# A change to a kernel

A Trainium2 kernel in Tile. Each change is traced through the code before it is run; then its result is given, and at the end why.

## The inputs

From the reference program:

~~~python
D_MODEL = 1024
BATCH = 1
SEQ = 512
DEPTH = 2
GRID_W = 64
CTX_LEN = 256
HEAD_DIM = 64
NA_HEADS = 6
NA_DIM = NA_HEADS * HEAD_DIM
NA_ROWS = 8
NA_COLS = 16
NA_QBLOCK = 16
NA_KSPAN = 32
HG_HEADS = 6
HG_DK = 64
HG_DV = 64
HG_DIM = HG_HEADS * HG_DV
HG_CHUNK = 64
CONV_DIM = 256
CONV_WIDTH = 3
MIX_DIM = NA_DIM + HG_DIM + CONV_DIM
N_EXPERTS = 16
EXPERT_DIM = 512
EC_CAPACITY_FACTOR = 2
ROPE_BASE = 10000.0
NORM_EPS = 1e-6
N_MOD = 6
N_A_LAYERS = DEPTH // 2
N_B_LAYERS = DEPTH - N_A_LAYERS
A_HEADS = D_MODEL // (2 * HEAD_DIM)
A_VDIM = 2 * HEAD_DIM
A_QK_WIDTH = A_HEADS * 2 * HEAD_DIM
A_V_WIDTH = A_HEADS * A_VDIM
B_HEADS = D_MODEL // HEAD_DIM
B_WIDTH = B_HEADS * HEAD_DIM
FFN_HIDDEN = 256 * ((8 * D_MODEL // 3 + 255) // 256)
BLOCK_Q = 128
NUM_BUCKETS = 32
MAX_DISTANCE = 128
N_MOD_2 = 9
EPS = 1e-6
_drawn_inputs = setup_inputs
def setup_inputs(seed=0):
    out = dict(first_inputs(seed))
    for name, value in second_inputs(seed + 1).items():
        if name != "x":
            out[name + "_2"] = value
    return out
def setup_inputs(seed=0):
    import zlib
    import numpy as np
    out = dict(_drawn_inputs(seed))
    spreads = {}
    factors = {'na_q_norm': 8.0,
     'na_k_norm': 8.0,
     'na_rpb': 6.395,
     'hg_norm': 3.269,
     'norm_g_2': 7.381,
     'a_lambda_2': 37.638,
     'a_subln_g_2': 25.517,
     'kv_ada_b_2': 7.976,
     'kv_norm_g_2': 8.0,
     'final_g_2': 8.079}
    for name, (base, spread) in spreads.items():
        noise = np.random.default_rng([zlib.crc32(name.encode()), seed]).standard_normal(out[name].shape)
        drawn = base * np.exp(spread * noise) if base else spread * noise
        out[name] = jnp.asarray(drawn.astype(out[name].dtype))
    for name, factor in factors.items():
        out[name] = (out[name] * factor).astype(out[name].dtype)
    return out
~~~

## The kernel

This version passes the check below. Parts that the changes do not touch are left out, as marked.

~~~python
import math
from contextlib import ExitStack
import numpy as np
import concourse.bass as bass
import concourse.tile as tile
from concourse import mybir
F32 = mybir.dt.float32
F32R = mybir.dt.float32r
I32 = mybir.dt.int32
BF16 = mybir.dt.bfloat16
AF = mybir.ActivationFunctionType
OP = mybir.AluOpType
AX = mybir.AxisListType
D, T, TC, KD = 1024, 512, 256, 8
HID, CHUNKS = 2816, (8, 7, 7)
NEG = -1.0e30
KSTART = (0, 8, 24, 32)
EPS = 1e-6
def vec_layout():
    off, n = {}, 0
    for name, w in (
        [(f"b_mod{l}", 48) for l in range(2)]
# ... lines 23 to 37 left out
VEC, NVEC = vec_layout()
class Net:
    def __init__(self, tc, es, a, out):
        self.tc, self.nc, self.es, self.a, self.out = tc, tc.nc, es, a, out
        self.n = 0
        self.background = []
        PS = bass.MemoryType.PSUM
        self.cp = es.enter_context(tc.tile_pool(name="cp", bufs=1))
        self.rp = es.enter_context(tc.tile_pool(name="rp", bufs=3))
        self.wp = es.enter_context(tc.tile_pool(name="wp", bufs=2))
        self.gp = es.enter_context(tc.tile_pool(name="gp", bufs=2))
        self.ps = es.enter_context(tc.tile_pool(name="ps", bufs=8, space=PS))
        self.sp = es.enter_context(tc.tile_pool(name="sp", bufs=4))
    def bank(self, shape=(128, 512)):
        return self.ps.tile(list(shape), F32, tag="b", name="b")
    def raw(self, src):
        n = src.free_size() if callable(src.free_size) else src.free_size
        t = self.rp.tile([128, 2048], F32, tag="raw", name="raw")
        self.nc.sync.dma_start(t[:, :n], src)
        return t[:, :n]
    def const(self, name, shape, src=None):
        t = self.cp.tile(list(shape), F32, name=name)
        if src is not None:
            self.nc.sync.dma_start(t, src)
        return t
    def small(self, w=8):
        return self.sp.tile([128, 16], F32, tag="small", name="small", bufs=24)[:, :w]
    def vec(self, name, i=0, w=1):
        o, _ = VEC[name]
        return self.vecs[:, o + i:o + i + w]
    def fill(self, n):
        while n > 0 and self.background:
            try:
                next(self.background[0])
                n -= 1
            except StopIteration:
                self.background.pop(0)
    def drain(self, gen):
        while gen in self.background:
            self.fill(1)
    def consts(self):
        nc, a = self.nc, self.a
        self.vecs = self.const("vecs", (128, NVEC), a["vecs"])
        self.ident = self.const("ident", (128, 128), a["ident"])
        self.causal = self.const("causal", (128, T), a["causal"])
        self.ones = self.cp.tile([128, 128], F32, name="ones")
        nc.vector.memset(self.ones, 1.0)
        self.eps = self.cp.tile([128, 1], F32, name="eps")
        nc.vector.memset(self.eps, EPS)
        self.junk = self.cp.tile([128, 1024], BF16, name="junk")
        self.mods, self.jobs2 = {}, {}
        self.halves = self.const("halves", (128, 2), a["halves"])
    def cond(self, name, cb):
        self.nc.sync.dma_start(cb, self.a[name].partition_broadcast(128) if False else bass.AP(
            tensor=self.a[name].tensor, offset=self.a[name].offset, ap=[[0, 128], [1, D]]))
        self.nc.scalar.activation(cb, cb, AF.Silu)
    def gemv(self, wT, tiles, targets):
        nc = self.nc
        for t in tiles:
            g = self.gp.tile([128, D], F32, tag="g", name="g")
            nc.gpsimd.dma_start(g, wT[t])
            for cb, dst, bias in targets:
                nc.vector.scalar_tensor_tensor(self.junk, g, 1.0, cb, op0=OP.mult, op1=OP.mult,
                                               accum_out=dst[:, t:t + 1])
                yield
        for cb, dst, bias in targets:
            lo, hi = tiles[0], tiles[-1] + 1
            nc.vector.tensor_add(dst[:, lo:hi], dst[:, lo:hi], bias[:, lo:hi])
        yield
    def split(self, src, nk):
        nc = self.nc
        hi = self.wp.tile([128, 8, 128], F32R, tag="wh", name="wh")
        lo = self.wp.tile([128, 8, 128], F32R, tag="wl", name="wl")
        h, l = hi[:, :nk], lo[:, :nk]
        nc.scalar.activation(h, src, AF.Copy)
        nc.vector.tensor_tensor(l, src, h.bitcast(F32), op=OP.subtract)
        return hi, lo
    def split_act(self, src, hi, lo):
        self.nc.scalar.activation(hi, src, AF.Copy)
        self.nc.vector.tensor_tensor(lo, src, hi.bitcast(F32), op=OP.subtract)
    def mm3(self, out, w, h, nk, k0=0):
        nc = self.nc
        (wh, wl), (hh, hl) = w, h
        for k in range(nk):
            nc.tensor.matmul(out, wh[:, k], hh[k0 + k], start=(k == 0), stop=False)
            nc.tensor.matmul(out, wh[:, k], hl[k0 + k], start=False, stop=False)
            nc.tensor.matmul(out, wl[:, k], hh[k0 + k], start=False, stop=(k == nk - 1))
    def sq_add(self, st, x, k):
        nc = self.nc
        n = x.shape[-1]
        if k == 0:
            st["acc"] = self.tp.tile([128, T], F32, tag="acc", name="acc", bufs=2)[:, :n]
            nc.scalar.activation(st["acc"], x, AF.Square)
        else:
            sq = self.tp.tile([128, T], F32, tag="t2", name="sq")[:, :n]
# ... lines 133 to 137 left out
    def newton(self, y, v):
        nc = self.nc
        w = v.shape[-1]
        nc.vector.tensor_scalar(y.bitcast(I32), v.bitcast(I32), -0.5, 1597463007.0, op0=OP.mult, op1=OP.add)
        t = self.small(w)
        for _ in range(3):
            nc.vector.tensor_mul(t, y, y)
            nc.vector.scalar_tensor_tensor(t, t, -0.5, v, op0=OP.mult, op1=OP.mult)
            nc.vector.scalar_tensor_tensor(y, t, 1.5, y, op0=OP.add, op1=OP.mult)
    def rstd(self, st):
        nc = self.nc
        n = st["acc"].shape[-1]
        nt = n // 128
        p = self.bank()
        for i in range(nt):
            nc.tensor.matmul(p[:, i:i + 1], st["acc"][:, i * 128:(i + 1) * 128], self.ones[:, 0:1],
                             start=(i == 0), stop=False, skip_group_check=True)
        for i in range(nt):
            nc.tensor.matmul(p[:, i:i + 1], st["last"][:, i * 128:(i + 1) * 128], self.ones[:, 0:1],
                             start=False, stop=(i == nt - 1), skip_group_check=True)
        v, y = self.small(nt), self.small(nt)
        nc.vector.tensor_scalar(v, p[:, :nt], 1.0 / D, EPS, op0=OP.mult, op1=OP.add)
        self.newton(y, v)
        r = self.bank()[:, :n]
        for i in range(nt):
            nc.tensor.transpose(r[:, i * 128:(i + 1) * 128], y[:, i:i + 1].to_broadcast([128, 128]), self.ident)
        return r
    def stats(self, x):
        st = {}
        for k in range(KD):
            self.sq_add(st, x[k], k)
        return st
    def normed(self, x, r, A, B, split=True):
        nc = self.nc
        n = x[0].shape[-1]
        tag = "s" if n == T else "c"
        hh, hl = [], []
        for k in range(KD):
            if split:
                d = self.tp.tile([128, T], F32, tag="t2", name="nt")[:, :n]
            else:
                d = self.bp.tile([128, n], F32, tag=tag, name="nh")
            nc.vector.tensor_mul(d, x[k], r)
            nc.vector.tensor_scalar(d, d, A[:, k:k + 1], B[:, k:k + 1], op0=OP.mult, op1=OP.add)
            if split:
                hi = self.bp.tile([128, n], F32R, tag=tag, name="hh")
                lo = self.bp.tile([128, n], F32R, tag=tag, name="hl")
                self.split_act(d, hi, lo)
                hh.append(hi)
                hl.append(lo)
            else:
                hh.append(d)
        return (hh, hl) if split else hh
    def mod_scale(self, w, sc):
        t = self.cp.tile([128, KD], F32, name=f"ms{self.n}")
        self.n += 1
        self.nc.vector.scalar_tensor_tensor(t, sc, 1.0, w, op0=OP.add, op1=OP.mult)
        return t
    def residual(self, x, k, p, gate, st):
        self.nc.vector.scalar_tensor_tensor(x[k], p, gate[:, k:k + 1], x[k], op0=OP.mult, op1=OP.add)
        if st is not None:
            self.sq_add(st, x[k], k)
    def ffn(self, i, h, gate, st):
        nc, x = self.nc, self.x
        w_in, w_out = self.a["ffn_in"][i], self.a["ffn_out"][i]
        f0, o0 = 0, 0
        for c, nf in enumerate(CHUNKS):
            hh, hl = [], []
            for f in range(f0, f0 + nf):
                r = self.raw(w_in[f]).rearrange("p (g k m) -> p g k m", g=2, k=8)
                w = [self.split(r[:, g], 8) for g in range(2)]
                p = []
# ... lines 210 to 213 left out
                s = self.tp.tile([128, T], F32, tag="t2", name="s")
                nc.scalar.activation(s, p[0], AF.Silu)
                nc.vector.tensor_mul(s, s, p[1])
                hi = self.ep.tile([128, T], F32R, tag="e", name="hi")
                lo = self.ep.tile([128, T], F32R, tag="e", name="lo")
# ... lines 219 to 234 left out
    def project(self, w, nf, h, evac):
        for f2 in range(nf // 2):
            r = self.raw(w[f2]).rearrange("p (e k m) -> p e k m", e=2, k=8)
            for e in range(2):
                ws = self.split(r[:, e], 8)
                b = self.bank()
                self.mm3(b, ws, h, 8)
                evac(2 * f2 + e, b)
            self.fill(self.rate)
    def block2(self, st):
        tc, nc, a, x = self.tc, self.nc, self.a, self.x
        if True:
            for l in range(2):
                m = self.mods["ada", l]
                self.drain(self.jobs2["ada", l])
                if l == 1:
                    self.drain(self.jobs2["kv"])
                    km = self.mods["kv"]
                    r = self.rstd(st)
                    h = self.normed(x, r, self.mod_scale(self.vec("kv_norm_g", 0, 8), km[:, 8:16]),
                                    km[:, 0:8])
                    self.shared_kv(h)
                else:
                    r = self.rstd(st)
                for j in range(3):
                    if j:
                        r = self.rstd(st)
                    sh, sc, g = (m[:, (3 * j + q) * 8:(3 * j + q + 1) * 8] for q in range(3))
                    A = self.mod_scale(self.vec(f"norm_g{l}{j}", 0, 8), sc)
                    h = self.normed(x, r, A, sh)
                    st = {}
                    if j != 1:
                        gt = self.cp.tile([128, KD], F32, name=f"gt{l}{j}")
                        nc.vector.tensor_scalar(gt, g, 0.5, None, op0=OP.mult)
                        self.ffn(2 * l + j // 2, h, gt, st)
                    elif l == 0:
                        self.diff_attention(h, g, st)
                    else:
                        self.forgetting(h, g, st)
            r = self.rstd(st)
            for k in range(KD):
                t = self.tp.tile([128, T], F32, tag="t2", name="ot")
                nc.vector.scalar_tensor_tensor(t, x[k], self.vec("final_g", k), r,
                                               op0=OP.mult, op1=OP.mult)
                nc.sync.dma_start(self.out[k], t)
    def transposed(self, dst, src, n, engine="act"):
        nc = self.nc
        p = self.bank()
        for j in range(n):
            nc.tensor.transpose(p[:, j * 128:(j + 1) * 128], src[:, j * 128:(j + 1) * 128], self.ident)
        pv = p[:, :n * 128].rearrange("p (j m) -> p j m", m=128)
        if engine == "act":
            nc.scalar.activation(dst, pv, AF.Copy)
        else:
            nc.vector.tensor_copy(dst, pv)
    def transposed2(self, src):
        nc = self.nc
        p = self.bank()
        for j in range(4):
            nc.tensor.transpose(p[:, j * 128:(j + 1) * 128], src[:, j * 128:(j + 1) * 128], self.ident)
        out = []
        for u in range(2):
            t = self.bp.tile([128, 2, 128], F32, tag="c", name="vt")
            nc.scalar.activation(t, p[:, 256 * u:256 * u + 256].rearrange("p (j m) -> p j m", m=128), AF.Copy)
            out.append(t)
        return out
    def toeplitz(self):
        nc, tc, a = self.nc, self.tc, self.a
        tb = self.small(8)[:32]
        nc.sync.dma_start(tb, a["rel_bias"])
        for lo, hi in ((0, 512), (512, 640)):
            n = hi - lo
            oh = self.tp.tile([32, T], F32, tag="t2", name="oh")[:, :n]
            nc.sync.dma_start(oh, a["buckets"][:, lo:hi])
            row = self.tp.tile([8, T], F32, tag="t2", name="row")[:, :n]
            b = self.bank()
            nc.tensor.matmul(b[:8, :n], tb, oh, start=True, stop=True)
            nc.scalar.activation(row, b[:8, :n], AF.Copy)
            nc.sync.dma_start(a["scratch_rows"][:, lo:hi], row)
        mask = self.causal
        s = a["scratch_rows"]
        bias = []
        for h in range(8):
            g = self.tp.tile([128, T], F32, tag="t2", name="hk")
            nc.sync.dma_start(g, bass.AP(tensor=s.tensor, offset=s.offset + h * 640, ap=[[1, 128], [1, T]]))
            t = self.bp.tile([128, T], F32, tag="s", name="bias")
            nc.vector.tensor_add(t, g[:, ::-1], mask)
            bias.append(t)
        return bias
    def diff_attention(self, h, gate, st):
# ... lines 325 to 327 left out
        def evac(f, b):
            if f < 16:
                t = self.ep.tile([128, T], F32, tag="e", name="qk")
                nc.scalar.activation(t, b, AF.Copy, scale=0.125 if f < 8 else 1.0)
                (q if f < 8 else k)[f % 8] = t
            else:
                t = self.tp.tile([128, T], F32, tag="t2", name="v")
                nc.scalar.activation(t, b, AF.Copy)
                vt[f - 16] = self.transposed2(t)
        self.project(a["qkv"], 24, h, evac)
        bias = self.toeplitz()
        lp = self.tp.tile([128, 256], F32, tag="lp", name="lp")
        nc.sync.dma_start(lp, bass.AP(tensor=a["a_lambda"].tensor, offset=a["a_lambda"].offset, ap=[[0, 128], [1, 256]]))
        lv = self.small(4)
        for e in range(2):
# ... lines 343 to 347 left out
        nlam = self.cp.tile([128, 1], F32, name="nlam")
        li = 0.8 - 0.6 * math.exp(-0.3 * 0)
        nc.vector.tensor_scalar(nlam, lv[:, 2:3], li, None, op0=OP.subtract)
        g8 = self.cp.tile([128, 1], F32, name="g8")
        nc.vector.tensor_scalar(g8, self.vec("subln"), 1.0 - li, None, op0=OP.mult)
        mix = [self.bp.tile([128, T], F32, tag="s", name="mix") for _ in range(8)]
        for i in range(4):
            n = 128 * (i + 1)
            qs = slice(128 * i, 128 * (i + 1))
            for half in range(2):
                o = self.tp.tile([128, 4, 128], F32, tag="t2", name="o")
# ... lines 359 to 363 left out
    def diff_head(self, hd, i, q, k, bias, vt, nlam, o):
# ... lines 365 to 368 left out
        for m in range(2):
            b = self.bank()
            nc.tensor.matmul(b[:, :n], q[hd][64 * m:64 * m + 64, qs], k[hd][64 * m:64 * m + 64, :n],
                             start=True, stop=True)
            t = self.tp.tile([128, T], F32, tag="t2", name="e")
# ... lines 374 to 382 left out
        wt = self.tp.tile([128, 4, 128], F32, tag="t2", name="wt")
        self.transposed(wt[:, :i + 1], e[0], i + 1)
        b = self.bank()
        for j in range(i + 1):
            nc.tensor.matmul(b[:, :128], wt[:, j], vt[hd][j // 2][:, j % 2], start=(j == 0), stop=(j == i))
        nc.scalar.activation(o, b[:, :128], AF.Copy)
    def sub_norm(self, o, dst, g8):
        nc = self.nc
        t = self.tp.tile([128, 4, 128], F32, tag="t2", name="oa")
# ... lines 392 to 404 left out
        for e in range(4):
            nc.scalar.activation(dst[e], b[:, e * 128:(e + 1) * 128], AF.Copy, scale=g8)
    def out_project(self, w, mix, gate, st):
        hh, hl = [], []
        for k in range(KD):
            hi = self.bp.tile([128, T], F32R, tag="s", name="mh")
            lo = self.bp.tile([128, T], F32R, tag="s", name="ml")
            self.split_act(mix[k], hi, lo)
            hh.append(hi)
            hl.append(lo)
        self.project(w, 8, (hh, hl), lambda f, b: self.residual(self.x, f, b, gate, st))
    def shared_kv(self, h):
# ... lines 417 to 419 left out
        wh = self.wp.tile([128, 8, 128], F32R, tag="wh", name="wh")
        wl = self.wp.tile([128, 8, 128], F32R, tag="wl", name="wl")
# ... lines 422 to 425 left out
        z = self.tp.tile([16, T], F32, tag="t2", name="fz")
        F = self.tp.tile([16, T], F32, tag="t2", name="F")
# ... lines 428 to 430 left out
        nc.scalar.activation(F, F, AF.Ln, bias=1.0)
        nc.vector.scalar_tensor_tensor(z, z, 0.0, F, op0=OP.min, op1=OP.subtract)
        one = self.tp.tile([16, T], F32, tag="t2", name="one")
        nc.vector.memset(one, 1.0)
        nc.vector.tensor_tensor_scan(F, one, z, 0.0, OP.mult, OP.add)
        self.Fq = self.cp.tile([128, 4, 16], F32, name="Fq")
# ... lines 437 to 441 left out
        def evac(f, b):
            t = self.tp.tile([128, T], F32, tag="t2", name="kv")
            nc.scalar.activation(t, b, AF.Copy)
            if f < 8:
                nc.sync.dma_start(ks[f], t)
            else:
                t2 = self.tp.tile([128, 4, 128], F32, tag="t2", name="kv2")
                self.transposed(t2, t, 4)
                nc.sync.dma_start(vs[f - 8], t2)
        self.project(a["kv"], 16, h, evac)
    def forgetting(self, h, gate, st):
        nc, a, x = self.nc, self.a, self.x
        q, k = {}, {}
        vt = []
        def evac(f, b):
            t = self.ep.tile([128, T], F32, tag="e", name="qk")
            nc.scalar.activation(t, b, AF.Copy, scale=0.125)
            q[f] = t
            t = self.ep.tile([128, T], F32, tag="e", name="qk")
            nc.sync.dma_start(t, a["scratch_k"][f])
            k[f] = t
            vt.append([])
            for u in range(2):
                t = self.bp.tile([128, 2, 128], F32, tag="c", name="vt")
                nc.sync.dma_start(t, a["scratch_v"][f][:, 2 * u:2 * u + 2])
                vt[f].append(t)
        self.project(a["b_q"], 8, h, evac)
        mask = self.causal
        mix = []
        for p in range(8):
            po = self.ps.tile([128, 512], F32, tag="b", name="po")
            for e in range(2):
# ... lines 474 to 478 left out
                fk = self.tp.tile([128, T], F32, tag="t2", name="fk")
                nc.scalar.activation(fk, b, AF.Copy)
                for i in range(4):
# ... lines 482 to 485 left out
                    t = self.tp.tile([128, T], F32, tag="t2", name="e")
# ... lines 487 to 495 left out
                    pt = self.tp.tile([128, 4, 128], F32, tag="t2", name="pt")
                    self.transposed(pt[:, :i + 1], t, i + 1)
                    for j in range(i + 1):
                        nc.tensor.matmul(po[es, qs], vt[p][j // 2][:, j % 2, es], pt[:, j],
                                         start=(i == 0 and j == 0), stop=(i == 3 and j == i), skip_group_check=True)
            t = self.bp.tile([128, T], F32, tag="s", name="mix")
            nc.scalar.activation(t, po, AF.Copy)
            mix.append(t)
            self.fill(self.rate)
        self.out_project(a["b_o"], mix, gate, st)
    def load_x(self, src, n):
        out = []
        for k in range(KD):
            t = self.bp.tile([128, n], F32, tag="s" if n == T else "c", name="x")
            self.nc.sync.dma_start(t, src[k])
            out.append(t)
        return out
    def lower_bounds(self):
        nc = self.nc
        self.lb = {}
        for dr in range(2):
            o, _ = VEC["lb"]
            l0 = self.vecs[:, o + dr * 6:o + dr * 6 + 3]
            l1 = self.vecs[:, o + dr * 6 + 3:o + dr * 6 + 6]
            t = self.cp.tile([128, 16], F32, name=f"lb{dr}")
            d, sp, A, C = t[:, 0:3], t[:, 3:6], t[:, 6:9], t[:, 9:12]
            nc.vector.tensor_sub(d, l0, l1)
            nc.scalar.activation(sp, d, AF.Abs)
            nc.scalar.activation(sp, sp, AF.Exp, scale=-1.0)
            nc.scalar.activation(sp, sp, AF.Ln, bias=1.0)
            nc.vector.scalar_tensor_tensor(A, d, 0.0, sp, op0=OP.max, op1=OP.add)
            nc.vector.tensor_scalar(A, A, -1.0, None, op0=OP.mult)
            nc.vector.scalar_tensor_tensor(C, d, 0.0, sp, op0=OP.min, op1=OP.subtract)
            nc.vector.tensor_sub(t[:, 12:15], C, A)
            self.lb[dr] = (A, C, t[:, 12:15])
    def mixer(self, l, x, cx, r, rc):
# ... lines 532 to 536 left out
        hc = self.normed(cx, rc, self.mod_scale(w1, mc[:, 8:16]), mc[:, 0:8], split=False)
        w = a[f"w_in{l}"]
        order = ([(n, p) for p in range(3) for n in ("nq", "nk", "nv")]
                 + [(n, p) for p in range(2) for n in ("cc", "cu", "cb")]
# ... lines 541 to 543 left out
        with self.tc.tile_pool(name="mpa", bufs=1) as mp:
            self.mp = BPool(mp, {"nb": 3, "bias": 3, "cz": 2})
            self.na_bias_load(l)
            self.mix_in(l, w, order, h, hc, na, cv, mix, mixc, need)
        with self.tc.tile_pool(name="mpb", bufs=1) as mp:
            self.mp = BPool(mp, {"t1": 5, "x": 5, "sc": 6, "dg": 2})
            for p in range(3):
                self.hgrn(l, p, mix, mixc, need)
# ... lines 552 to 577 left out
    def head_rstd(self, segs, n, eps=EPS):
        nc = self.nc
        nt = [s.shape[-1] // 128 for s in segs]
        p = self.bank()
        j = 0
        for s, m in zip(segs, nt):
            sq = self.tp.tile([128, T], F32, tag="t2", name="hsq")[:, :m * 128]
# ... lines 585 to 592 left out
        for m in nt:
            b = self.bank()[:, :m * 128]
            yb = self.tp.tile([128, T], F32, tag="t2", name="yb")[:, :m * 128]
# ... lines 596 to 602 left out
    def na_evac(self, l, n, p, b, bc, d):
        nc = self.nc
        if n == "nv":
            bv = b.rearrange("p (r c) -> p r c", c=64)
            d["v"] = []
            for g in range(2):
                t = self.tp.tile([128, T], F32, tag="t2", name="v")
# ... lines 610 to 616 left out
                v = self.bp.tile([128, 4, 128], F32, tag="s", name="nv")
                nc.scalar.activation(v, o.rearrange("p (q m) -> p q m", q=4), AF.Copy)
                d["v"].append(v)
            t = self.tp.tile([128, T], F32, tag="t2", name="v")[:, :TC]
            nc.scalar.activation(t, bc, AF.Copy)
            v = self.bp.tile([128, 2, 128], F32, tag="c", name="nvc")
# ... lines 623 to 632 left out
        for s, rb in zip(segs, rs):
            m = s.shape[-1]
            t = self.tp.tile([128, T], F32, tag="t2", name="qn")[:, :m]
            nc.scalar.activation(t, s, AF.Copy, scale=w)
            if m == TC:
                o = self.bp.tile([128, TC], F32, tag="c", name="qc")
# ... lines 639 to 644 left out
            u = self.tp.tile([128, T], F32, tag="t2", name="qs")
            o = self.bp.tile([128, T], F32, tag="s", name="q")
# ... lines 647 to 654 left out
    def na_bias_load(self, l):
        parts = [self.mp.tile([128, 2, 265], F32, tag="nb", name="nb") for _ in range(3)]
        w = self.a[f"rpb{l}"]
        for q in range(3):
            for r in range(8):
                self.nc.sync.dma_start(
                    parts[q][16 * r:16 * r + 16],
                    bass.AP(tensor=w.tensor, offset=w.offset + 2 * q * 520 + r * 31, ap=[[1, 16], [520, 2], [1, 265]]))
        self.nb = parts
    def na_bias(self, hd, v):
        s = self.nb[hd // 2][:, hd % 2, 8 * v:8 * v + 249]
        view = bass.AP(tensor=s.tensor, offset=s.offset + 7 * 31 + 31, ap=[s.ap[0], [-31, 8], [-1, 32]])
        t = self.mp.tile([128, 8, 32], F32, tag="bias", name="bias")
        self.nc.vector.tensor_add(t, view, self.namask[:, v])
        return t
    def na_attention(self, l, p, d, mix, mixc, need):
# ... lines 671 to 673 left out
        po = self.bank()
        for e in range(2):
            hd, es = 2 * p + e, slice(64 * e, 64 * e + 64)
            bias = {}
            for j in range(4):
# ... lines 679 to 685 left out
                t = self.tp.tile([128, T], F32, tag="t2", name="e")
# ... lines 687 to 696 left out
                pt = self.tp.tile([128, 4, 128], F32, tag="t2", name="pt")
# ... lines 698 to 702 left out
        m = self.bp.tile([128, T], F32, tag="s", name="mix")
# ... lines 704 to 707 left out
        po = self.bank()
        for e in range(2):
            es = slice(64 * e, 64 * e + 64)
            for i in range(2):
# ... lines 712 to 714 left out
                t = self.tp.tile([128, T], F32, tag="t2", name="e")[:, :TC]
# ... lines 716 to 720 left out
                pt = self.tp.tile([128, 4, 128], F32, tag="t2", name="pt")[:, :2]
# ... lines 722 to 725 left out
        m = self.bp.tile([128, TC], F32, tag="c", name="mixc")
        nc.scalar.activation(m, po[:, :TC], AF.Copy)
        mixc[p] = m
    def conv(self, l, n, p, b, bc, d, mix, mixc):
        nc = self.nc
        o, _ = VEC[f"conv_w{l}"]
        for key, s in (("l", b), ("c", bc)):
# ... lines 733 to 735 left out
            if n == "cc":
                d[key] = self.mp.tile([128, T + 8], F32, tag="cz", name="cz")
# ... lines 738 to 740 left out
            elif n == "cu":
                z = d[key]
                nc.vector.tensor_mul(z[:, 1:m + 1], z[:, 1:m + 1], s)
                y = self.bp.tile([128, m], F32, tag="s" if key == "l" else "c", name="mix")
# ... lines 745 to 752 left out
    def hg_evac(self, n, p, b, bc):
        nc = self.nc
        for key, s in (("c", bc), ("l", b)):
            if s is None:
                continue
            t = self.tp.tile([128, T], F32, tag="t2", name=n)[:, :s.shape[-1]]
            if n == "hg":
                nc.scalar.activation(t, s, AF.Silu)
            else:
                nc.scalar.activation(t, s, AF.Copy, scale=0.125 if n == "hq" else 1.0)
            nc.sync.dma_start(self.a[f"scratch_{n}{key}"][p], t)
    def hg_load(self, p, n, key):
        t = self.bp.tile([128, T if key == "l" else TC], F32, tag="s" if key == "l" else "c", name=n)
        self.nc.sync.dma_start(t, self.a[f"scratch_{n}{key}"][p])
        return t
    def hg_gates(self, l, p, dr, z):
        nc = self.nc
        n = z.shape[-1]
        tmp = lambda nm: self.tp.tile([128, T], F32, tag="t2", name=nm)[:, :n]
        A, C, CA = self.lb[dr]
# ... lines 773 to 775 left out
        nc.scalar.activation(ls, ls, AF.Ln, bias=1.0)
# ... lines 777 to 790 left out
        c = self.bp.tile([128, n], F32, tag="s" if n == T else "c", name="cum")
# ... lines 792 to 797 left out
    def hgrn(self, l, p, mix, mixc, need):
# ... lines 799 to 807 left out
        state = [self.bp.tile([128, 8, 64], F32, tag="s", name=f"st{dr}") for dr in range(2)]
        kv = [self.bp.tile([128, 8, 64], F32, tag="s", name=f"kv{dr}") for dr in range(2)]
        dk = [self.small(6), self.small(6)]
        for s in segs:
# ... lines 812 to 816 left out
            vt[s] = self.bp.tile([128, n // 128, 128], F32, tag="s" if s == "l" else "c", name="hvt")
# ... lines 818 to 820 left out
        for s in outs:
            n = T if s == "l" else TC
            tag = "s" if s == "l" else "c"
            ks[s] = self.bp.tile([128, n], F32, tag=tag, name="ks")
            nc.vector.tensor_add(ks[s], d["hf"][s], d["hb"][s])
            for dr in range(2):
                qt[s, dr] = self.bp.tile([128, n], F32, tag=tag, name="hqt")
# ... lines 828 to 844 left out
        for s in outs:
# ... lines 846 to 860 left out
            o = self.tp.tile([128, T], F32, tag="t2", name="ho")[:, :n]
            nc.scalar.activation(o, po, AF.Copy, scale=self.vec(f"hg_norm{l}"))
            nc.vector.tensor_mul(o, o, rb)
            m = self.bp.tile([128, n], F32, tag="s" if s == "l" else "c", name="mix")
            nc.vector.tensor_mul(m, o, d["hg"][s])
            (mix if s == "l" else mixc)[3 + p] = m
    def hg_inter(self, s, sl, ch, d, cum, tot, vt, qt, kv, out):
# ... lines 868 to 871 left out
        ke = [self.mp.tile([128, TC], F32, tag="t1", name="ke") for _ in range(2)]
        for dr, nm in enumerate(("hf", "hb")):
            a = cum[s, dr][:, sl]
            rest = self.mp.tile([128, TC], F32, tag="t1", name="rest")
# ... lines 876 to 881 left out
            if out:
                e = self.mp.tile([128, TC], F32, tag="t1", name="qe")
# ... lines 884 to 888 left out
        kt = self.tp.tile([128, 4, 128], F32, tag="t2", name="kt")
# ... lines 890 to 899 left out
    def hg_scores(self, sl, q, kf, kb, ks, cf, cb):
# ... lines 901 to 903 left out
        for lv, b in enumerate((64, 32, 16, 8, 4, 2, 1)):
            nb = 256 // (2 * b)
            view = lambda t: t[:, sl].rearrange("p (n h b) -> p n h b", h=2, b=b)
            X = []
            for dr, (arr, kk) in enumerate(((cf, kf), (cb, kb))):
                x = self.mp.tile([128, TC], F32, tag="x", name="x")
# ... lines 910 to 936 left out
        for i in range(2):
            o = sl.start + 128 * i
            t = self.mp.tile([128, 2, 128], F32, tag="sc", name="sc")
            dg = self.mp.tile([128, 2, 32], F32, tag="dg", name="dg")
            for e in range(2):
# ... lines 942 to 946 left out
                f = self.tp.tile([128, 11, 32], F32, tag="t2", name="fm")
# ... lines 948 to 954 left out
    def mix_out(self, l, x, cx, mix, mixc, st, stc):
        nc, a = self.nc, self.a
        g, gc = self.mods["lat", l][:, 16:24], self.mods["ctx", l][:, 16:24]
        hh, hl = [], []
        for k in range(KD):
            hi = self.bp.tile([128, T], F32R, tag="s", name="mh")
            lo = self.bp.tile([128, T], F32R, tag="s", name="ml")
            self.split_act(mix[k], hi, lo)
            hh.append(hi)
            hl.append(lo)
        for f2 in range(4):
            raw = self.raw(a[f"w_out{l}"][f2]).rearrange("p (e k m) -> p e k m", e=2, k=8)
            for e in range(2):
                f = 2 * f2 + e
                ws = self.split(raw[:, e], 8)
                b = self.bank()
                self.mm3(b, ws, (hh, hl), 8)
                self.residual(x, f, b, g, st)
                if cx is not None:
                    bc = self.bank()[:, :TC]
                    for k in range(8):
                        nc.tensor.matmul(bc, raw[:, e, k], mixc[k], start=(k == 0), stop=(k == 7))
                    self.residual(cx, f, bc, gc, stc)
            self.fill(self.rate)
    def route(self, l, x, st, m, cap, scratch):
# ... lines 980 to 984 left out
        wr = self.cp.tile([128, 8, 16], F32, name=f"wr{l}{n}")
# ... lines 986 to 991 left out
        aux = self.cp.tile([128, 4, 17], F32, name=f"aux{l}{n}")
# ... lines 993 to 1006 left out
        wk = self.tp.tile([16, T], F32, tag="t2", name="wk")[:, :n]
# ... lines 1008 to 1013 left out
        cum = self.tp.tile([16, T], F32, tag="t2", name="cum")[:, :n]
        one = self.tp.tile([16, T], F32, tag="t2", name="one")[:, :n]
# ... lines 1016 to 1018 left out
        ps = self.bank()
        for i in range(nt):
            nc.tensor.transpose(ps[:, i * 16:(i + 1) * 16], cum[:, i * 128:(i + 1) * 128], self.ident[:16, :16])
        slot = self.small(16 * nt) if nt == 1 else self.cp.tile([128, nt, 16], F32, name=f"slot{l}{n}")
        nc.vector.tensor_copy(slot, ps[:, :16 * nt].rearrange("p (i e) -> p i e", e=16))
        for i in range(nt):
            for half in range(2):
# ... lines 1026 to 1028 left out
                t = self.tp.tile([128, T], F32, tag="t2", name="ht")
# ... lines 1030 to 1032 left out
        idx = self.cp.tile([128, ng], I32, name=f"idx{l}{n}")
        idf = self.cp.tile([128, ng], F32, name=f"idf{l}{n}")
        val = self.cp.tile([128, ng], F32, name=f"val{l}{n}")
        one = self.slots[cap].rearrange("p (e c) -> p e c", e=ne)
        own = self.own[cap]
        for g in range(ng):
            p = self.bank()[:, :17]
            for i in range(nt):
                oh = self.tp.tile([128, 128], F32, tag="oh", name="oh")
                nc.vector.tensor_tensor(oh.rearrange("p (e c) -> p e c", e=ne), one,
                                        slot[:, i, g * ne:(g + 1) * ne].unsqueeze(2).to_broadcast([128, ne, cap]),
                                        op=OP.is_equal)
                nc.tensor.matmul(p, oh, aux[:, i], start=(i == 0), stop=(i == nt - 1))
            nc.vector.tensor_copy(idf[:, g:g + 1], p[:, 0:1])
            nc.vector.scalar_tensor_tensor(self.junk[:, :ne], p[:, 1 + g * ne:1 + (g + 1) * ne], 1.0, own,
# ... lines 1048 to 1050 left out
    def gathered(self, scratch, idx):
        nc = self.nc
        out = []
        for half in range(2):
            t = self.bp.tile([128, T], F32, tag="s", name="gt")
            nc.gpsimd.indirect_dma_start(out=t, out_offset=None, in_=scratch[half],
                                         in_offset=bass.IndirectOffsetOnAxis(ap=idx, axis=0))
            o = self.bp.tile([128, 4, 128], F32, tag="s", name="xg")
            self.transposed(o, t, 4)
            out.append(o)
        return out
    def moe(self, l, x, st, cx, stc):
        nc, a = self.nc, self.a
        sets = []
        ml = self.mods["lat", l]
        r = self.route(l, x, st, ml, 64, [a["scratch_h0"], a["scratch_h1"]])
        sets.append((x, r, ml[:, 40:48], 64, [a["scratch_h0"], a["scratch_h1"]], {}))
        if cx is not None:
            mc = self.mods["ctx", l]
            r = self.route(l, cx, stc, mc, 32, [a["scratch_c0"], a["scratch_c1"]])
            sets.append((cx, r, mc[:, 40:48], 32, [a["scratch_c0"], a["scratch_c1"]], {}))
        for qd in range(4):
            units = []
            for si, (xx, (idx, idf, val), gate, cap, scr, _) in enumerate(sets):
                ng = cap // 32
                for g in range(ng):
                    gg = qd * ng + g
                    units.append(dict(si=si, cap=cap, xg=self.gathered(scr, idx[:, gg:gg + 1]), e0=g * (128 // cap),
                                      idf=idf[:, gg:gg + 1], val=val[:, gg:gg + 1]))
            acc = [[self.bank(), self.bank()] for u in units]
            for k in range(KD):
                for gu in range(2):
                    w = self.raw(a[f"exp_gu{l}"][qd, k, gu]).rearrange("p (e f) -> p e f", e=4)
                    for u, b in zip(units, acc):
                        self.expert_mm(u, b[gu], u["xg"][k // 4][:, k % 4], w, k == 0, k == KD - 1)
            for u, b in zip(units, acc):
                s = self.tp.tile([128, T], F32, tag="t2", name="es")
                nc.scalar.activation(s, b[0], AF.Silu)
                nc.vector.tensor_mul(s, s, b[1])
                u["h"] = self.bp.tile([128, 4, 128], F32, tag="s", name="eh")
                self.transposed(u["h"], s, 4)
            acc = [[self.bank(), self.bank()] for u in units]
            for f in range(4):
                for half in range(2):
                    w = self.raw(a[f"exp_dn{l}"][qd, f, half]).rearrange("p (e f) -> p e f", e=4)
                    for u, b in zip(units, acc):
                        self.expert_mm(u, b[half], u["h"][:, f], w, f == 0, f == 3)
            for u, b in zip(units, acc):
                n = sets[u["si"]][0][0].shape[-1]
                u["o"] = []
                for half in range(2):
                    t = self.tp.tile([128, T], F32, tag="t2", name="eo")
                    nc.scalar.activation(t, b[half], AF.Copy, scale=u["val"])
                    hi = self.bp.tile([128, T], F32R, tag="s", name="oh")
                    lo = self.bp.tile([128, T], F32R, tag="s", name="ol")
                    self.split_act(t, hi, lo)
                    u["o"].append((hi, lo))
                u["oh"] = self.bp.tile([128, n], F32R, tag="s" if n == T else "c", name="onehot")
                nc.vector.tensor_scalar(u["oh"], self.iota[:, :n], u["idf"], None, op0=OP.is_equal)
            for si, (xx, _, gate, cap, _, stn) in enumerate(sets):
                n = xx[0].shape[-1]
                mine = [u for u in units if u["si"] == si]
                for d in range(KD):
                    b = self.bank()[:, :n]
                    ops = [(u["o"][d // 4][q][:, (d % 4) * 128:(d % 4 + 1) * 128], u["oh"]) for u in mine for q in range(2)]
                    for i, (lhsT, rhs) in enumerate(ops):
                        nc.tensor.matmul(b, lhsT, rhs, start=(i == 0), stop=(i == len(ops) - 1))
                    self.residual(xx, d, b, gate, stn if qd == 3 else None)
            self.fill(2 * self.rate)
        return [s[5] for s in sets]
    def expert_mm(self, u, out, xg, w, start, stop):
        cap = u["cap"]
        for e in range(128 // cap):
            es = slice(e * cap, (e + 1) * cap)
            self.nc.tensor.matmul(out[es], xg[:, es], w[:, u["e0"] + e], start=start, stop=stop)
    def block1_consts(self, pool):
        a = self.a
        def const(name, shape):
            t = pool.tile(list(shape), F32, name=name)
            self.nc.sync.dma_start(t, a[name])
            return t
        self.rot = const("rot", (128, 128))
        self.cos = const("cos", (128, T))
        self.sin = const("sin", (128, T))
        self.namask = const("namask", (128, 3, 8, 32))
        self.resets = const("resets", (128, T))
        self.finemask = const("finemask", (128, 11, 32))
        self.offdiag = const("offdiag", (128, 128))
        self.iota = const("iota", (128, T))
        self.tokens = const("tokens", (128, 4))
        self.slots = {c: const(f"slots{c}", (128, 128)) for c in (64, 32)}
        self.own = {c: const(f"own{c}", (128, 128 // c)) for c in (64, 32)}
    def run(self):
        tc, nc, a, es = self.tc, self.nc, self.a, self.es
        tp = es.enter_context(tc.tile_pool(name="tp", bufs=1))
        bp = es.enter_context(tc.tile_pool(name="bp", bufs=1))
        self.tp = BPool(tp, {"t2": 8, "oh": 3})
        self.bp = BPool(bp, {"s": 30, "c": 22})
        self.rate = 1
        cbs = {}
        for n in ("c", "c_ctx"):
            cbs[n] = self.gp.tile([128, D], F32, tag="cb", name="cb", bufs=2)
            self.cond(n, cbs[n])
        jobs = {}
        for l in range(2):
            for n in ("lat", "ctx"):
                self.mods[n, l] = self.cp.tile([128, 48], F32, name=f"m{n}{l}")
# ... lines 1158 to 1164 left out
        x, cx = self.load_x(a["xT"], T), self.load_x(a["ctxT"], TC)
        st, stc = self.stats(x), self.stats(cx)
        self.drain(jobs["first", 0])
        with tc.tile_pool(name="b1", bufs=1) as b1:
            self.block1_consts(b1)
            self.lower_bounds()
            for l in range(2):
# ... lines 1172 to 1180 left out
                self.mix_out(l, x, cx, mix, mixc, st, stc)
                sts = self.moe(l, x, st, cx, stc)
# ... lines 1183 to 1187 left out
        with tc.tile_pool(name="b2", bufs=1) as b2:
            self.ep = BPool(b2, {"e": 16})
            self.block2(st)
    def block2_mods(self):
        a = self.a
        cb = self.gp.tile([128, D], F32, tag="cb", name="cb", bufs=2)
        self.cond("c_2", cb)
        for key, w, b, n in ((("ada", 0), "adaT0", "ada_b0", 72), ("kv", "kvT", "kv_ada_b", 16),
                             (("ada", 1), "adaT1", "ada_b1", 72)):
            m = self.mods[key] = self.cp.tile([128, n], F32, name=f"m{w}")
            job = self.gemv(a[w], range(n), [(cb, m, self.vec(b, 0, n))])
            self.jobs2[key] = job
            self.background.append(job)
class BPool:
    def __init__(self, pool, bufs):
        self.pool, self.bufs = pool, bufs
    def tile(self, shape, dtype, tag=None, name=None, bufs=None):
        return self.pool.tile(shape, dtype, tag=tag or name, name=name, bufs=bufs or self.bufs.get(tag, 1))
def packed_vecs(i):
    v = np.zeros((128, NVEC), np.float32)
    def put(name, arr):
        o, w = VEC[name]
        v[:arr.shape[0], o:o + w] = arr
    cols = lambda u: u.reshape(-1, 128).T
    for l in range(2):
# ... lines 1213 to 1218 left out
        for n in ("na_q_norm", "na_k_norm", "hg_norm"):
            put(f"{n}{l}", np.tile(i[n][l], 2)[:, None])
# ... lines 1221 to 1228 left out
def tiles2(w):
    n = w.shape[1]
    return np.ascontiguousarray(
        w.reshape(8, 128, n // 256, 2, 128).transpose(2, 1, 3, 0, 4)).reshape(n // 256, 128, 2048)
def shape_consts():
# ... lines 1234 to 1264 left out
        same = s // (2 * b) == q // (2 * b)
# ... lines 1266 to 1269 left out
    o["finemask"] = np.tile(f, (4, 1, 1))
# ... lines 1271 to 1280 left out
SCRATCH = {f"scratch_h{n}{k}": (3, 128, T if k == "l" else TC) for n in "qfbig" for k in "lc"}
# ... lines 1282 to 1297 left out
        o[f"w_in{l}"] = tiles2(i["w_in"][l].reshape(D, 30, 128)[:, order].reshape(D, -1))
# ... lines 1299 to 1317 left out
    o["kv"], o["b_q"], o["b_o"] = tiles2(i["kv_w_2"]), tiles2(i["b_w_q_2"][0]), tiles2(i["b_w_o_2"][0])
# ... lines 1319 to 1324 left out
def kernel(**inputs):
# ... lines 1326 to 1329 left out
    a = {k[3:]: nc.dram_tensor(k, v.shape, F32, kind="ExternalInput").ap() for k, v in arrays.items()}
    a.update({k: nc.dram_tensor(k, s, F32, kind="Internal").ap() for k, s in SCRATCH.items()})
    out = nc.dram_tensor("out", (8, 128, T), F32, kind="ExternalOutput").ap()
# ... lines 1333 to 1339 left out
~~~

## The check

Each version is built for the chip and then run in the instruction-level simulator with its race detector on. The run must end, and the outputs must be finite and agree with the reference within bounds. A version can fail by a data race, a semaphore race, a deadlock, NaN or inf, wrong values, a read of memory that it has not written, or a refusal by the build. The simulator fills memory that was never written with NaN and refuses most reads of bytes that still belong to an earlier tile. Tile gives a tile its slot at its first write; tiles of one tag take their slots in the order in which the code first writes them, while other ready work may be reordered; a deadlock over slots is found when the kernel is built.

## Change 1, to the kernel above

~~~diff
--- before.py
+++ after.py
@@ -46,10 +46,12 @@
         self.rp = es.enter_context(tc.tile_pool(name="rp", bufs=3))
         self.wp = es.enter_context(tc.tile_pool(name="wp", bufs=2))
         self.gp = es.enter_context(tc.tile_pool(name="gp", bufs=2))
-        self.ps = es.enter_context(tc.tile_pool(name="ps", bufs=8, space=PS))
+        self.ps = es.enter_context(tc.tile_pool(name="ps", bufs=1, space=PS))
         self.sp = es.enter_context(tc.tile_pool(name="sp", bufs=4))
-    def bank(self, shape=(128, 512)):
-        return self.ps.tile(list(shape), F32, tag="b", name="b")
+    def mark(self, label):
+        pass
+    def bank(self, shape=(128, 512), tag="b"):
+        return self.ps.tile(list(shape), F32, tag=tag, name="b", bufs={"b": 4, "s": 2, "t": 1, "o": 1}[tag])
     def raw(self, src):
         n = src.free_size() if callable(src.free_size) else src.free_size
         t = self.rp.tile([128, 2048], F32, tag="raw", name="raw")
@@ -248,6 +250,7 @@
                 m = self.mods["ada", l]
                 self.drain(self.jobs2["ada", l])
                 if l == 1:
+                    self.mark("kv")
                     self.drain(self.jobs2["kv"])
                     km = self.mods["kv"]
                     r = self.rstd(st)
@@ -257,6 +260,7 @@
                 else:
                     r = self.rstd(st)
                 for j in range(3):
+                    self.mark(f"b2 {l}{j}")
                     if j:
                         r = self.rstd(st)
                     sh, sc, g = (m[:, (3 * j + q) * 8:(3 * j + q + 1) * 8] for q in range(3))
@@ -277,9 +281,9 @@
                 nc.vector.scalar_tensor_tensor(t, x[k], self.vec("final_g", k), r,
                                                op0=OP.mult, op1=OP.mult)
                 nc.sync.dma_start(self.out[k], t)
-    def transposed(self, dst, src, n, engine="act"):
-        nc = self.nc
-        p = self.bank()
+    def transposed(self, dst, src, n, engine="act", tag="b"):
+        nc = self.nc
+        p = self.bank(tag=tag)
         for j in range(n):
             nc.tensor.transpose(p[:, j * 128:(j + 1) * 128], src[:, j * 128:(j + 1) * 128], self.ident)
         pv = p[:, :n * 128].rearrange("p (j m) -> p j m", m=128)
@@ -335,6 +339,7 @@
                 nc.scalar.activation(t, b, AF.Copy)
                 vt[f - 16] = self.transposed2(t)
         self.project(a["qkv"], 24, h, evac)
+        self.mark("diff")
         bias = self.toeplitz()
         lp = self.tp.tile([128, 256], F32, tag="lp", name="lp")
         nc.sync.dma_start(lp, bass.AP(tensor=a["a_lambda"].tensor, offset=a["a_lambda"].offset, ap=[[0, 128], [1, 256]]))
@@ -367,10 +372,10 @@
         qs = slice(128 * i, n)
         e, sm = [], self.small(8)
         for m in range(2):
-            b = self.bank()
+            b = self.bank(tag="s")
             nc.tensor.matmul(b[:, :n], q[hd][64 * m:64 * m + 64, qs], k[hd][64 * m:64 * m + 64, :n],
                              start=True, stop=True)
-            t = self.tp.tile([128, T], F32, tag="t2", name="e")
+            t = self.tp.tile([128, T], F32, tag="e2", name="e")
             nc.vector.tensor_tensor_reduce(t[:, :n], b[:, :n], bias[hd][:, 384 - 128 * i:512], 1.0, -3.0e38,
                                            OP.add, OP.max, sm[:, m:m + 1])
             nc.vector.tensor_scalar(sm[:, 2 + m:3 + m], sm[:, m:m + 1], -1.0, None, op0=OP.mult)
@@ -380,9 +385,9 @@
         nc.vector.tensor_mul(sm[:, 7:8], sm[:, 7:8], nlam)
         nc.vector.tensor_scalar(e[1][:, :n], e[1][:, :n], sm[:, 7:8], None, op0=OP.mult)
         nc.vector.scalar_tensor_tensor(e[0][:, :n], e[0][:, :n], sm[:, 6:7], e[1][:, :n], op0=OP.mult, op1=OP.add)
-        wt = self.tp.tile([128, 4, 128], F32, tag="t2", name="wt")
-        self.transposed(wt[:, :i + 1], e[0], i + 1)
-        b = self.bank()
+        wt = self.tp.tile([128, 4, 128], F32, tag="wt", name="wt")
+        self.transposed(wt[:, :i + 1], e[0], i + 1, tag="t")
+        b = self.bank(tag="o")
         for j in range(i + 1):
             nc.tensor.matmul(b[:, :128], wt[:, j], vt[hd][j // 2][:, j % 2], start=(j == 0), stop=(j == i))
         nc.scalar.activation(o, b[:, :128], AF.Copy)
@@ -405,6 +410,7 @@
         for e in range(4):
             nc.scalar.activation(dst[e], b[:, e * 128:(e + 1) * 128], AF.Copy, scale=g8)
     def out_project(self, w, mix, gate, st):
+        self.mark("o_proj")
         hh, hl = [], []
         for k in range(KD):
             hi = self.bp.tile([128, T], F32R, tag="s", name="mh")
@@ -466,10 +472,11 @@
                 nc.sync.dma_start(t, a["scratch_v"][f][:, 2 * u:2 * u + 2])
                 vt[f].append(t)
         self.project(a["b_q"], 8, h, evac)
+        self.mark("forget")
         mask = self.causal
         mix = []
         for p in range(8):
-            po = self.ps.tile([128, 512], F32, tag="b", name="po")
+            po = self.bank()
             for e in range(2):
                 hd, es = 2 * p + e, slice(64 * e, 64 * e + 64)
                 b = self.bank()
@@ -536,6 +543,7 @@
         h = self.normed(x, r, self.mod_scale(w1, ml[:, 8:16]), ml[:, 0:8])
         hc = self.normed(cx, rc, self.mod_scale(w1, mc[:, 8:16]), mc[:, 0:8], split=False)
         w = a[f"w_in{l}"]
+        self.mark(f"w_in{l}")
         order = ([(n, p) for p in range(3) for n in ("nq", "nk", "nv")]
                  + [(n, p) for p in range(2) for n in ("cc", "cu", "cb")]
                  + [(n, p) for p in range(3) for n in ("hq", "hf", "hb", "hi", "hg")])
@@ -548,6 +556,7 @@
         with self.tc.tile_pool(name="mpb", bufs=1) as mp:
             self.mp = BPool(mp, {"t1": 5, "x": 5, "sc": 6, "dg": 2})
             for p in range(3):
+                self.mark(f"hgrn{l}{p}")
                 self.hgrn(l, p, mix, mixc, need)
                 self.fill(4 * self.rate)
         return mix, mixc
@@ -1070,6 +1079,7 @@
             r = self.route(l, cx, stc, mc, 32, [a["scratch_c0"], a["scratch_c1"]])
             sets.append((cx, r, mc[:, 40:48], 32, [a["scratch_c0"], a["scratch_c1"]], {}))
         for qd in range(4):
+            self.mark(f"moe{l} quad{qd}")
             units = []
             for si, (xx, (idx, idf, val), gate, cap, scr, _) in enumerate(sets):
                 ng = cap // 32
@@ -1144,8 +1154,8 @@
         tc, nc, a, es = self.tc, self.nc, self.a, self.es
         tp = es.enter_context(tc.tile_pool(name="tp", bufs=1))
         bp = es.enter_context(tc.tile_pool(name="bp", bufs=1))
-        self.tp = BPool(tp, {"t2": 8, "oh": 3})
-        self.bp = BPool(bp, {"s": 30, "c": 22})
+        self.tp = BPool(tp, {"t2": 5, "oh": 3, "e2":4,"wt":2})
+        self.bp = BPool(bp, {"s": 27, "c": 22})
         self.rate = 1
         cbs = {}
         for n in ("c", "c_ctx"):
@@ -1162,6 +1172,7 @@
             jobs["first", l] = self.gemv(a[f"modT{l}"], range(16), [lat, ctx])
             jobs["rest", l] = self.gemv(a[f"modT{l}"], range(16, 48), [lat, ctx] if l == 0 else [lat])
         self.background = [jobs["first", 0], jobs["rest", 0], jobs["first", 1], jobs["rest", 1]]
+        self.mark("start")
         x, cx = self.load_x(a["xT"], T), self.load_x(a["ctxT"], TC)
         st, stc = self.stats(x), self.stats(cx)
         self.drain(jobs["first", 0])
@@ -1178,7 +1189,9 @@
                 x = self.load_x(a["scratch_x"] if l else a["xT"], T)
                 cx = self.load_x(a["ctxT"], TC) if l == 0 else None
                 st, stc = {}, {}
+                self.mark(f"mix_out{l}")
                 self.mix_out(l, x, cx, mix, mixc, st, stc)
+                self.mark(f"moe{l}")
                 sts = self.moe(l, x, st, cx, stc)
                 st, stc = sts[0], sts[-1]
                 if l == 0:
~~~

### Trace

1. The hunks in order.
 - `Net.__init__`: the pool `ps` goes from `bufs=8` to `bufs=1`. `bank` gains `tag`, with counts b 4, s 2, t 1, o 1. An empty `mark` is added.
 - `block2`: two `mark` calls.
 - `transposed`: takes a `tag` and passes it to `bank`.
 - `diff_attention`: one `mark`.
 - `diff_head`: the score bank moves to PSUM tag `s`, tile `e` moves from `t2` to `e2`, `wt` moves to its own tag `wt`, its transposes go to PSUM tag `t`, and the output bank to `o`.
 - `out_project`: one `mark`.
 - `forgetting`: `po` now comes from `self.bank()`, plus a `mark`.
 - `mixer`, `moe`: `mark` calls.
 - `run`: `t2` 8 to 5, new `e2` 4 and `wt` 2, SBUF tag `s` 30 to 27, plus `mark` calls.

2. The `mark` calls. The body is `pass`, so no instruction, slot or wait changes. `l`, `j` and `qd` are bound where the printed f-strings use them. Nothing follows from these lines.

3. SBUF space. `e2` tiles are [128, 512] F32, 2048 bytes per partition, and `wt` is [128, 4, 128], also 2048. The change is t2 -3, e2 +4, wt +2, s -3 tiles, which sums to 0 bytes. PSUM is 4 + 2 + 1 + 1 = 8 tiles of one 2 KiB bank each, and the Trainium skill's PSUM page gives 8 banks per partition. Both spaces fit.

4. Does SBUF tag `s` at 27 hold the largest printed live set?
 - `normed` in block 2 holds x 8, hh 8 and hl 8, in all 24.
 - `diff_attention` after the projection holds x 8, bias 8 and mix 8, in all 24.
 - `out_project` at k=0 holds x 8 + mix 8 + 2 = 18. At k=3 it is 8 + 5 + 8 = 21, and at k=7 it is 8 + 1 + 16 = 25.
 - `mix_out` has the same shape and reaches 25.
 - `moe` while writing `u["o"]` holds x 8 + 12 + 2 onehots = 22. The `h` tiles are already done with by then.

 All of these are within 27.

5. Does `t2` at 5 suffice? In `diff_head`, only `o` from the caller remains on `t2`. `forgetting` shows `fk`, `e` and `pt`, which is 3. `toeplitz` shows `oh` and `row`, and after them `g`. `hg_gates`, `sub_norm` and `na_evac` are partly left out, so their totals cannot be formed. No finding is taken from them.

6. `e2` and `wt`. One head writes two `e` tiles, so four slots cover two heads. `wt` has one tile per head and two slots. The `e` tiles are last read by the combining op and the transpose, and `wt` by the matmul into `b`, all inside the same `diff_head` call, so a later head always finds slots freed by an earlier one.

7. PSUM tags in `diff_head`. `s` has 2 banks for m=0 and m=1, both read by `tensor_tensor_reduce` before the next head needs them. `t` has 1 bank, evacuated by `nc.scalar.activation(dst, pv, AF.Copy)` before the matmuls into `o` can read `wt`. `o` has 1 bank, read by the last activation. No cycle exists: each bank is released by work that needs only tiles already granted and slots (`e2`, `small`, `wt`, the caller's `o` on `t2`) that earlier work frees.

8. Everything else still uses the default tag `b`, which now has 4 banks where 8 served before. The users are taken in turn. `rstd` holds `p`, then `r`: 2. `project` holds 1 per output, plus 1 in an evac that transposes. `forgetting` holds `po`, `b` and the bank of `transposed`, so about 3 or 4 with the unseen lines. `mix_out` holds `b` and `bc`: 2.

9. `moe` is the remaining user of `b`. At l=0, `cx = self.load_x(a["ctxT"], TC) if l == 0 else None` gives a real cx, so `sets` has two entries with cap 64 and 32. `ng = cap // 32` gives 2 and 1, so `units` has 3 members. Then `acc = [[self.bank(), self.bank()] for u in units]` names 6 tiles of tag `b`.

10. First writes by hand, qd=0, k=0.
 - gu=0: `expert_mm(u, b[gu], ...)` first writes u0.b0, u1.b0 and u2.b0, taking slots 1, 2 and 3.
 - gu=1: u0.b1 takes slot 4. u1.b1 is the fifth tile and needs a released slot.

 When is u0.b0 released? Its accumulation runs with `k == 0` as start and `k == KD - 1` as stop, through k=7. Its reader is `nc.scalar.activation(s, b[0], AF.Silu)`, after that loop. The same holds for u1.b0, u2.b0 and u0.b1, so no slot frees before k=7 is done.

11. Could the scheduler run k=1..7 of u0 early and so free slots 1 and 4? Each weight comes from `self.raw`, tag `raw`, with 3 slots. The tile w(0,1) must be read by u1.b1, which has no bank, so w(0,1) stays held. w(1,0) can be consumed by the three b0 tiles and freed. w(1,1) and w(2,1) likewise wait on u1.b1 and stay held. All three `raw` slots then hold w(0,1), w(1,1) and w(2,1), so w(3,0) can never be loaded. u0.b0 therefore never reaches k=7. Reordering does not open the cycle: u1.b1 waits on a bank, the bank waits on k=7, k=7 waits on a `raw` slot, and that slot waits on u1.b1.

12. Could `s`, `t` or `o` banks be lent to `b`? Without `offset=`, slots are shared only within a tag, and `moe` passes no tag, so those 4 banks lie idle there. The second `acc`, for `exp_dn`, also needs 6 and would block alike. At l=1 there are 2 units and 4 banks, which fits, but l=0 comes first.

13. Operand legality. `po = self.bank()` has the shape and dtype of the former tile. The new tags move only where tiles lie. VectorE and ScalarE read F32 PSUM as before, and at most one tensor input of each printed instruction is in PSUM, as the skill's PSUM page requires.

14. Weighing. Space, `s`, `e2`, `wt` and the new PSUM tags close. The unseen `t2` counts stay open and could only add another slot wait. The six accumulators of `moe` at l=0 against four banks form a cycle on every schedule, and such slot cycles are detected when the kernel is built, before any data runs. The forecast is a deadlock over the PSUM slots of tag `b`.

Verdict before the run: it deadlocks (chance of passing: 3 in 100).

### Result

The version deadlocked.

~~~text
DeadlockException: Deadlock detected!
Tile bias_10281 (needed by I-10282, InstTensorTensor from kernel.py::677) is waiting for a slot of tag 'bias' (without tag= or offset=, a tile's tag is its name) of pool 'mpa' (bufs=3); all of that tag's slots are held by bias_10179, bias_10205, bias_10255.
Tile b_7863 (needed by I-7880, InstMatmult from kernel.py::1135) is waiting for a slot of tag 'b' (without tag= or offset=, a tile's tag is its name) of pool 'ps' (bufs=4); all of that tag's slots are held by b_7860, b_7861, b_7862, b_7864.
Tile raw_7926 (needed by I-7927, InstDMACopy from kernel.py::58) is waiting for a slot of tag 'raw' (without tag= or offset=, a tile's tag is its name) of pool 'rp' (bufs=3); all of that tag's slots are held by raw_7876, raw_7896, raw_7916.
Tile g_16123 (needed by I-16124, InstDMACopy from kernel.py::100) is waiting for a slot of tag 'g' (without tag= or offset=, a tile's tag is its name) of pool 'gp' (bufs=2); all of that tag's slots are held by g_15825, g_15828.
If the tiles on a line above must be live at the same time, raise bufs= for their tag or give some of them another tag.
  line 1346, in kernel: with tile.TileContext(nc) as tc, ExitStack() as es:
~~~

## Trying a fix

Steps 9 to 11 found this: b_7863 is u1.b1, and its holders b_7860, b_7861, b_7862 and b_7864 are u0.b0, u0.b1, u1.b0 and u2.b0. The holders raw_7876, raw_7896 and raw_7916 are w(0,1), w(1,1) and w(2,1), and raw_7926 is w(3,0). The repair needs six banks.

~~~diff
--- before.py
+++ after.py
@@ -1088,5 +1088,5 @@
                     units.append(dict(si=si, cap=cap, xg=self.gathered(scr, idx[:, gg:gg + 1]), e0=g * (128 // cap),
                                       idf=idf[:, gg:gg + 1], val=val[:, gg:gg + 1]))
-            acc = [[self.bank(), self.bank()] for u in units]
+            acc = [[self.bank(tag="s" if u["si"] else "b") for _ in range(2)] for u in units]
             for k in range(KD):
                 for gu in range(2):
@@ -1100,5 +1100,5 @@
                 u["h"] = self.bp.tile([128, 4, 128], F32, tag="s", name="eh")
                 self.transposed(u["h"], s, 4)
-            acc = [[self.bank(), self.bank()] for u in units]
+            acc = [[self.bank(tag="s" if u["si"] else "b") for _ in range(2)] for u in units]
             for f in range(4):
                 for half in range(2):
~~~

At l=0 the two units of `si` 0 take four `b` banks and the unit of `si` 1 takes both `s` banks, so all six accumulators have slots; at l=1 four `b` banks suffice. Both `acc` lists are covered, the transposes between them follow the release of earlier banks, and PSUM stays at eight. The risk is a second fault in `block2`, where left-out lines use five `t2` slots or four `b` banks. Passing is likelier. Chance of passing: 82 in 100.

The patched version passed the check.

The run confirms that six accumulators at l=0 fit four `b` and two `s` banks, and that the t2, e2 and s counts hold; it was not run on a chip. It does not test the two `acc` hunks apart, though `exp_dn` needs six banks too. The patch cures the fault and keeps the whole split. The split itself, which the patch keeps, gives up spare banks: in `moe` at l=0 the transposes share four `b` slots with accumulators, where eight served before.

## Why change 1 failed

The rule, from the code and the message: tiles that must be live at the same time on every schedule must not outnumber their tag's slots, and idle slots of other tags do not help. Before the change one tag had eight slots, so the six accumulators at l=0 fitted with two to spare. The `bias` and `g` waits are likely consequences.

On a chip. The build stops while the instructions are being ordered, so no program exists and nothing reaches a chip.

The trace in hindsight. The forecast was right, by the real cause. Steps 9 to 11 decided it. One step is false: step 9 says "`moe` is the remaining user of `b`", but `toeplitz`, `head_rstd`, `na_attention` and `route` also call `self.bank()` and were not examined. Step 5 left `t2` open because of left-out lines, and step 8 guessed "about 3 or 4" for `forgetting`. The patched version passed with `t2` at 5, `s` at 27, `e2` at 4 and `b` at 4, which settles those counts.

To carry over. When a tag's slots are reduced or split among several tags, count for every user that stays on the tag, including blocks the change was not made for, the tiles open together at the largest trip. Then check whether the other pools they depend on, such as that of the weights, let any of them finish early.
